# A change to a kernel

A Trainium2 kernel in raw Bass. Each change is traced through the code before it is run; then its result is given, and at the end why.

## The inputs

From the reference program:

~~~python
D_MODEL = 1024
BATCH = 1
SEQ = 512
DEPTH = 2
HEAD_DIM = 64
N_TOK_HEADS = 12
N_KV_HEADS = 3
GQA_GROUP = N_TOK_HEADS // N_KV_HEADS
N_MEM_HEADS = 4
N_MEM = 256
Q_W = N_TOK_HEADS * HEAD_DIM
KV_W = N_KV_HEADS * HEAD_DIM
QM_W = N_MEM_HEADS * HEAD_DIM
IN_W = Q_W + 2 * KV_W + QM_W
MIX_WIDTH = Q_W + QM_W
D_FF = -(-8 * D_MODEL // (3 * 256)) * 256
N_MIXERS = 3
BLOCK = 128
A_RADIUS = 128
C_GROUPS = ((128, 1), (512, 4), (2048, 16))
ROPE_THETA = 500000.0
ROPE_DIMS = HEAD_DIM // 4
AXIAL_THETA = 10000.0
GRID_W = 64
EPS = 1e-6
N_A = (DEPTH + 2) // N_MIXERS
N_B = (DEPTH + 1) // N_MIXERS
ATTN_SCALE = HEAD_DIM ** -0.5
DEPTH_2 = 1
RW_HEADS = 8
RW_HEAD_DIM = 64
RW_DIM = RW_HEADS * RW_HEAD_DIM
W_LORA = 64
A_LORA = 64
G_LORA = 128
GN_EPS = 64e-5
MLA_HEADS = 8
QK_NOPE = 64
QK_ROPE = 32
V_HEAD = 64
Q_LORA = 384
KV_LORA = 256
ROPE_THETA_2 = 10000.0
Q_BLOCK = 128
N_GROUPS = 4
EXPERTS_PER_GROUP = 8
N_EXPERTS = N_GROUPS * EXPERTS_PER_GROUP
TOP_K = 2
D_EXPERT = 256
def setup_inputs(seed=0):
    out = dict(first_inputs(seed))
    for name, value in second_inputs(seed + 1).items():
        if name != "x":
            out[name + "_2"] = value
    return out
def setup_inputs(seed=0):
    import zlib
    import numpy as np
    out = dict(_drawn_inputs(seed))
    spreads = {}
    factors = {'mem_norm_g': 2.865,
     'attn_sink': 8.0,
     'qk_norm_g': 7.762,
     'g_ffn_post': 2.87,
     'mix_norm_g_2': 5.446,
     'rw_w_up_2': 27.824,
     'rw_a0_2': 5.454,
     'rw_k_k_2': 24.824,
     'rw_k_a_2': 3.383,
     'rw_gn_w_2': 46.59,
     'rw_gn_b_2': 55.077,
     'mla_g_qa_2': 8.0,
     'mla_g_kva_2': 7.623,
     'ffn_norm_g_2': 14.521,
     'moe_b_group_2': 38.606,
     'moe_b_router_2': 44.701,
     'final_norm_g_2': 7.788}
    for name, (base, spread) in spreads.items():
        noise = np.random.default_rng([zlib.crc32(name.encode()), seed]).standard_normal(out[name].shape)
        drawn = base * np.exp(spread * noise) if base else spread * noise
        out[name] = __import__('jax').numpy.asarray(drawn.astype(out[name].dtype))
    for name, factor in factors.items():
        out[name] = (out[name] * factor).astype(out[name].dtype)
    return out
~~~

## The kernel

This version passes the check below. Parts that the changes do not touch are left out, as marked.

~~~python
from contextlib import ExitStack, nullcontext
import numpy as np
import concourse.bass as bass
from concourse import mybir
F32 = mybir.dt.float32
I32 = mybir.dt.int32
F32R = mybir.dt.float32r
U32 = mybir.dt.uint32
ALU = mybir.AluOpType
ACT = mybir.ActivationFunctionType
AX = mybir.AxisListType.X
P = 128
NT = 4
S = 512
D = 1024
NB = 24
# ... lines 17 to 23 left out
    parts, at = [], [0]
# ... lines 25 to 49 left out
    up = lambda n: (sc // (2 * n) == tc // (2 * n)) & (sc % (2 * n) < n) & (tc % (2 * n) >= n)
# ... lines 51 to 74 left out
class Count:
# ... lines 76 to 79 left out
    dma_start = indirect_dma_start = wait_ge = then_inc = sem_inc = same
# ... lines 81 to 85 left out
    last = None
# ... lines 87 to 89 left out
        self.sem, self.by, self.step, self.n, self.at = sem, by, step, 0, {}
    def up(self, *name):
        self.n += self.step
        self.at[name] = self.n
        self.by.last = (self.sem, self.n)
        return self.sem, self.step
# ... lines 96 to 98 left out
def build(nc, I, out, hn_scr, y_scr, x_scr, consts):
    with ExitStack() as ctx:
# ... lines 101 to 107 left out
        arena = ctx.enter_context(nc.sbuf_tensor("arena", [P, AR_N], F32))
        ps = [ctx.enter_context(nc.psum_tensor(f"ps{i}", [P, 512], F32))[:, :] for i in range(8)]
        def place(name, col, n, dt=F32):
            assert 0 <= col and col + n <= AR_N, (name, col, n)
            if dt == F32:
                return arena[:, col:col + n]
            return nc.alloc_sbuf_tensor_at(name, [P, n], dt, offset=arena_at + 4 * col)[:, :]
# ... lines 115 to 138 left out
        def small(n):
            stp[0] += n
            assert stp[0] <= 900
            return st[:, stp[0] - n:stp[0]]
        U0 = -(-(st0 + 900) // 8) * 8
# ... lines 144 to 157 left out
        def at(name, col, n):
            assert col + n <= 27648, name
            return place(name, U0 + col, n)
# ... lines 161 to 164 left out
        seat, freed = {}, [None] * 8
        class Turn:
            def __init__(self, ids):
                self.ids, self.n = list(ids), 0
        allb, mainb, sideb = Turn(range(8)), Turn(range(6)), Turn((6, 7))
        def bank(e, key, by, step, of=allb):
            b = of.ids[of.n % len(of.ids)]
            of.n += 1
            if freed[b] is not None:
                e.wait_ge(*freed[b][0][freed[b][1]])
            freed[b] = (by, step)
            key = key if isinstance(key, tuple) else (key,)
            assert key not in seat or not Mark.counting, key
            seat[key] = b
            return ps[b]
        held = lambda *key: ps[seat.get(key, 0) if Mark.counting else seat[key]]
        def mm(e, o, l, r, start, stop):
            return e.matmul(o, l, r, start=start, stop=stop, skip_group_check=True)
# ... lines 183 to 278 left out
        def a_norm_tile(e, tag, i):
            src, nt, D_, scr, g, dst = NORMS[tag]
            e.activation(scr(i), src(i), ACT.Square, scale=float(D_ ** -0.5), accum_out=NS[tag][0][:, i:i + 1]).then_inc(
# ... lines 282 to 325 left out
        def a_split(e, hi, view, *name):
            e.wait_ge(*v_half[name])
            e.activation(view(hi[1]), view(hi[0]), ACT.Copy).then_inc(*a_half.up(*name))
# ... lines 329 to 356 left out
        def a_mkv_bank(e, l, i):
            e.wait_ge(*p_mkv["mkv", l, i])
            bk = held("mkv", l, i)
            e.activation(KM[:, i, :], bk[:, 0:256], ACT.Copy).then_inc(*a_mkv.up("km", l, i))
            e.activation(VM[:, i, :], bk[:, 256:512], ACT.Copy).then_inc(*a_mkv.up("vm", l, i))
# ... lines 362 to 380 left out
        def a_mkv_turn(e, l, i, hp):
            e.wait_ge(*p_mkv["kms", l, i, hp])
            e.activation(KMS[:, :, 2 * hp:2 * hp + 2, i * P:(i + 1) * P], held("kms", l, i, hp).rearrange(
                "p (v h q) -> p v h q", v=2, h=2), ACT.Copy).then_inc(*a_mkv.up("kms", l, i, hp))
# ... lines 385 to 547 left out
        def a_qkv_bank(e, l, i, c):
            c0, n = CHUNKS[c]
            e.wait_ge(*p_qkv["qkv", l, i, c])
            e.activation(QKV[:, i, c0:c0 + n], held("qkv", l, i, c)[:, 0:n], ACT.Copy).then_inc(*a_qkv.up("out", l, i, c))
# ... lines 552 to 576 left out
        def v_head_norm(e, i):
# ... lines 578 to 586 left out
            e.tensor_scalar(ms, ms, 1 / 64.0, eps6, ALU.mult, ALU.add).then_inc(*v_qkv.up("mean", i))
# ... lines 588 to 603 left out
        def a_head_root(e, i):
            ms = TM[:, 0:15]
            e.wait_ge(*v_qkv["mean", i])
# ... lines 607 to 701 left out
        def a_divisors(e, u, last):
# ... lines 703 to 705 left out
            e.activation(RDEN, held("r", u["name"])[:, 0:256], ACT.Copy).then_inc(*a_att.up("r", u["name"]))
        def turned(u, k):
            return p_att[("turned", u["name"]) if k == u["n"] // P - 1 else ("t", u["name"], k)]
        def a_turns(e, u, old):
            if old:
                e.wait_ge(*p_att["pv", old])
            for k in range(u["n"] // P):
                if not on_vec(k):
                    e.wait_ge(*turned(u, k))
                    e.activation(u["pt"][:, k, :], held("t", u["name"], k), ACT.Copy).then_inc(*a_att.up("pt", u["name"], k))
# ... lines 716 to 740 left out
        def v_out(e, u):
            e.wait_ge(*p_att["pv", u["name"]])
            e.wait_ge(*a_att["r", u["name"]])
            two = lambda ap: ap[:, 0:256].rearrange("p (m q) -> p m q", m=2)
            e.tensor_tensor(u["o"], two(held("o", u["name"])), two(RDEN), ALU.mult).then_inc(*v_att.up("o", u["name"]))
# ... lines 746 to 781 left out
        def a_prepare(e, l, g, i):
# ... lines 783 to 786 left out
            e.activation(QST[:, gb, :, i * P:(i + 1) * P], held("q", l, g, i).rearrange("p (h q) -> p h q", h=4),
                         ACT.Copy).then_inc(*a_att.up("q", l, g, i))
            if g < 3:
                e.wait_ge(*p_att["k", l, g, i])
                e.activation(KST[:, gb, :, i * P:(i + 1) * P], held("k", l, g, i)[:, 0:256].rearrange(
                    "p (v q) -> p v q", v=2), ACT.Copy).then_inc(*a_att.up("k", l, g, i))
# ... lines 793 to 936 left out
        def a_post_step(e, tag, i):
# ... lines 938 to 943 left out
            if i and z["split"]:
                hi = z["split"][0]
                for x in ((), (), (), range(NT))[i - 1] if tag == ("dn", 1) else (i - 1,):
                    e.wait_ge(*v_half[(*tag, x)])
                    e.activation(tile_of(x)(hi[1]), tile_of(x)(hi[0]), ACT.Copy).then_inc(*a_half.up(*tag, x))
# ... lines 949 to 1016 left out
        def a_o_high(e, l, i):
            e.wait_ge(*v_half["O", l, i])
            e.activation(tile_of(i)(T16r), tile_of(i)(T16f), ACT.Copy).then_inc(*a_half.up("O", l, i))
        def a_wo(e, l):
# ... lines 1021 to 1024 left out
            for k in range(4):
                e.wait_ge(*v_half["W", l, k])
                e.activation(WOH[l][k][1], WOH[l][k][0], ACT.Copy).then_inc(*a_half.up("W", l, k))
# ... lines 1028 to 1267 left out
        def a_columns(e):
            first = a_rows(e, 0)
            seen = 0
            for s4, (c0, nc_) in enumerate(ZC):
                for q in range(nc_):
# ... lines 1273 to 1281 left out
                    e.activation(ZI[:, c % 2, 1:513], held("z", c), ACT.Copy).then_inc(*a_z.up("zi", c))
# ... lines 1283 to 1362 left out
        def a_rows(e, j):
# ... lines 1364 to 1371 left out
            e.activation(T5, k0_, ACT.Copy, scale=gcol("rw_k_k_2")[:, js]).then_inc(*a_rw.up("kk1", j))
# ... lines 1373 to 1418 left out
            e.scalar_tensor_tensor(ARt[:, :, 0:128], v4(T0), -1.0, v4(T5), ALU.mult, ALU.mult).then_inc(*v_rw.up("at", j))
# ... lines 1420 to 1439 left out
        def p_group_norm(e, j):
            e.wait_ge(*v_rw["y", j, 1])
            bk = bank(e, ("mean", j), v_rw, ("yc", j), sideb)
            mm(e, bk, k_("bmean"), y_, True, True).then_inc(*p_rw.up("mean", j))
# ... lines 1444 to 1465 left out
        def v_group_norm(e, j):
            BON = SETS[j % 2][3]
            yield 1
            e.wait_ge(*p_rw["mean", j])
            e.tensor_tensor(yc, y_, held("mean", j), ALU.subtract).then_inc(*v_rw.up("yc", j))
# ... lines 1471 to 1527 left out
        def a_front(e, j):
# ... lines 1529 to 1531 left out
            for x, dst in enumerate((VT[j % 2], Kt, Bt)):
                e.wait_ge(*p_rw["T", j, x])
                e.activation(dst, v4(held("T", j, x)), ACT.Copy).then_inc(*a_rw.up("T", j, x))
# ... lines 1535 to 1537 left out
            e.activation(AU.rearrange("p (h m) n -> p m h n", h=2)[:, :, :, 0:64], halves_of(held("T", j, 3)), ACT.Copy).then_inc(
# ... lines 1539 to 1541 left out
            e.activation(AU[:, :, 64:128], i8(held("us", j)), ACT.Copy).then_inc(*a_rw.up("us", j))
# ... lines 1543 to 1571 left out
        def p_middle(e, j):
# ... lines 1573 to 1609 left out
            eb_ = [bank(e, ("e", j, cc), v_rw, ("e", j, cc), mainb) for cc in range(2)]
            for two in pairs:
                for cc, cr in enumerate(SIDES):
                    for it in two:
                        m, hh, hs = item(it)
                        mm(e, eb_[cc][hs, m * 64:m * 64 + 64], Kt[cr, m, hs], Vt[cr, m, hs], m == 0, False)
            fb = [bank(e, ("f", j, cc), v_rw, ("f", j, cc), mainb) for cc in range(2)]
            e.wait_ge(*a_rw["pp", j, 1])
            for two in pairs:
                for cc, cr in enumerate(SIDES):
                    for it in two:
# ... lines 1621 to 1624 left out
            for two in pairs:
                for cc, cr in enumerate(SIDES):
                    for it in two:
# ... lines 1628 to 1630 left out
            qb = [bank(e, ("q2", j, cc), v_rw, ("q2", j, cc), mainb) for cc in range(2)]
            for two in pairs:
                for cc, cr in enumerate(SIDES):
                    for it in two:
# ... lines 1635 to 1637 left out
            yb = [bank(e, ("out", j, cc), v_rw, ("y", j, cc), sideb) for cc in range(2)]
            for two in pairs:
                for cc, cr in enumerate(SIDES):
                    for it in two:
                        m, hh, hs = item(it)
                        mm(e, yb[cc][hs, m * 64:m * 64 + 64], PP[cr, it, 64:128], GM[cr, it, 64:128], m == 0, False)
                for cc, cr in enumerate(SIDES):
                    for it in two:
# ... lines 1646 to 1648 left out
        def a_middle(e, j):
            for lv in range(5):
                for q in range(2):
                    e.wait_ge(*p_rw["t1", j, lv, q])
                    e.activation(T1b[:, 4 * q:4 * q + 4, :], held("t1", j, lv, q)[:, 0:256].rearrange("p (i n) -> p i n", i=4),
                                 ACT.Copy).then_inc(*a_rw.up("t1", j, lv, q))
# ... lines 1655 to 1657 left out
            for q in range(2):
                e.wait_ge(*p_rw["pp", j, q])
                e.activation(PP[:, 4 * q:4 * q + 4, :], v4(held("pp", j, q)), ACT.Copy).then_inc(*a_rw.up("pp", j, q))
# ... lines 1661 to 1663 left out
        def v_middle(e, j):
            ARt, KH, BH, BON, Wc = SETS[j % 2]
            m4 = lambda ap: ap[:, 0:256].rearrange("p (m n) -> p m n", m=4)
            for lv, n in enumerate(LEVELS):
# ... lines 1668 to 1690 left out
            for cc, cr in enumerate(SIDES):
# ... lines 1692 to 1703 left out
        def p_scan(e, j):
            of, beside = mainb, iter(())
            if j == 3:
                p_gate(e, j, mainb)
                first = seat["gate", j] + 1
                assert first < 6
                of = Turn([b for b in range(6) if b not in (first - 1, first)])
                beside = p_cq_first(e, Turn([first]))
# ... lines 1712 to 1720 left out
            for _ in beside:
# ... lines 1722 to 1724 left out
            for two in pairs:
                for cc, cr in enumerate(SIDES):
                    for it in two:
# ... lines 1728 to 1734 left out
        def a_scan(e, j):
            for _ in range(7):
                yield
        def v_scan(e, j):
# ... lines 1739 to 1747 left out
            for _ in beside:
# ... lines 1749 to 1754 left out
        def g_masks(e, j):
            GM = GMS[j % 2]
            for lv, n in enumerate(LEVELS):
# ... lines 1758 to 1766 left out
        def together(main, other):
            for _ in main:
                next(other, None)
            for _ in other:
                pass
        def recurrence(e, front, middle, scan, group_norm, rows):
            for _ in front(e, 0):
# ... lines 1774 to 1791 left out
        posf = small(4)
# ... lines 1793 to 1795 left out
        def v_angles(e):
# ... lines 1797 to 1810 left out
            e.tensor_scalar(nn, ang, float(1 / (2 * np.pi)), None, ALU.mult).then_inc(*mk)
# ... lines 1812 to 1819 left out
            c2 = float(np.float32(np.round((2 * np.pi - c1) * 2 ** 20) / 2 ** 20))
            c3 = float(2 * np.pi - c1 - c2)
# ... lines 1822 to 1836 left out
            e.tensor_scalar(nn, nn, -1.0, float(np.pi / 2), ALU.mult, ALU.add).then_inc(*mk)
# ... lines 1838 to 1890 left out
        def a_latent(e, other):
# ... lines 1892 to 1894 left out
            for name, dst, n in (("cq", CQ, 384), ("ck", CK, 288)):
                for i in range(NT):
                    if i % 2 == 0:
                        e.wait_ge(*p_la[name, i])
                        e.activation(dst[:, i, :], held(name, i)[:, 0:n], ACT.Copy).then_inc(*a_la.up(name, i))
# ... lines 1900 to 1907 left out
            for i in range(NT):
                e.wait_ge(*p_la["qu", i, 0])
                e.activation(QS[:, i, 0:4, :], held("qu", i, 0)[:, 0:384].rearrange("p (h d) -> p h d", h=4),
                             ACT.Copy).then_inc(*a_la.up("qu", i, 0))
            for i in range(NT):
                for h in range(2):
                    e.wait_ge(*p_la["kv", i, h])
                    b4 = held("kv", i, h).rearrange("p (h d) -> p h d", h=4)
                    e.activation(KF[:, i, 4 * h:4 * h + 4, 0:64], b4[:, :, 0:64], ACT.Copy).then_inc(*a_la.up("k", i, h))
                    e.activation(VV[:, i, 4 * h:4 * h + 4, :], b4[:, :, 64:128], ACT.Copy).then_inc(*a_la.up("v", i, h))
            for q in range(4):
                a_split(e, GX, chunk(1024 * q), "gx", q)
            for g in range(2):
                for s, dst in ((0, QTh), (1, KTh)):
                    for h in (0, 2):
                        e.wait_ge(*p_la["hT", g, s, h])
                        e.activation(dst[0:96, h, :], held("hT", g, s, h)[0:96, :], ACT.Copy).then_inc(
# ... lines 1925 to 1970 left out
        MH, ML = both("MH", U0 + 2048, 4096), both("ML", U0 + 8832, 4096)
        MT = k3(ML[0])
        HN = [at("HN0", 25600, 1024), PB2, at("HN2", 24576, 1024), at("HN3", 12928, 1024)]
        ms_n, rs_n = small(4), small(4)
        YLO = (both("YRL", U0, 2048), both("YML", U0 + 6272, 2048))
        YHI = [[both(f"YH{br}{k}", c, 512) for k, c in enumerate(cs)] for br, cs in enumerate((
            (U0 + 26624, U0 + 27136, U0 + 27648, U0 + 8320), (U0 + 26112, U0 + 24576, U0 + 25088, U0 + 25600)))]
# ... lines 1978 to 2112 left out
        def v_out_stage(e):
# ... lines 2114 to 2116 left out
            for h in range(2):
                if h == 0:
                    v_take(e, OUTJ(1), 4096)
                for i in range(NT):
# ... lines 2121 to 2123 left out
                    if h:
# ... lines 2125 to 2128 left out
                        e.tensor_scalar(ms_n[:, c], ms_n[:, c], eps6, None, ALU.add).then_inc(*v_ou.up("mean", i))
# ... lines 2130 to 2144 left out
        def a_keep(e, i):
            e.wait_ge(*v_ou["hn", i])
            e.dma_start(hn_scr.rearrange("(i p) d -> p i d", p=P)[:, i, :], HN[i]).then_inc(*d_hn.up("out", i))
        p_ro, v_ro, a_ro = mark("router_bank", pe), mark("router_step", vec), mark("router_exp", act)
# ... lines 2149 to 2160 left out
        CNT, XN, XEND, XSTA = [rbuf(1, 32) for _ in range(4)]
        OHP, OHB = at("OHP", 12928, 1024).rearrange("p (q i n) -> p q i n", q=2, i=4), rbuf(1, 192, 2, 4)
        C7, X7, XB = rbuf(1, 224), rbuf(1, 56).rearrange("p (j n) -> p j n", n=7), rbuf(1, 512)
        PS2, SQ2, G2, ISX, XB2, HX, HM, CM, CX, PRT, SLT = [rbuf(1, 8) for _ in range(11)]
        assert rp[0] <= 1408 and rp[1] <= 2560
        q4 = lambda ap: ap.rearrange("p (q i) -> p q i", q=2)
        ng, sg, gg, e2, w1, w2, dn = [small(4) for _ in range(7)]
# ... lines 2168 to 2174 stand in the diff
            e.wait_ge(*v_ou["h", i, 1])
            for k in range(8):
                t = mm(e, bk[:, 0:36], HT[:, k, i * P:(i + 1) * P], rw[:, k, :], k == 0, k == 7)
            t.then_inc(*p_ro.up("lg", i))
        def v_choose(e, i):
# ... lines 2180 to 2192 left out
            e.max_index(I8[:, i, :].bitcast(U32), M8[:, i, :], GL[:, i, :]).then_inc(*m)
            e.tensor_scalar(ng[:, c], M8[:, i, 0:1], -1.0, None, ALU.mult).then_inc(*v_ro.up("ng", i))
            m = go()
            e.tensor_copy(F8[:, i, :], I8[:, i, :].bitcast(U32)).then_inc(*m)
            m = go()
            e.tensor_scalar(OG[:, i, :], i4_, F8[:, i, 0:1], None, ALU.is_equal).then_inc(*m)
            m = go()
            e.tensor_scalar(OM[:, i, :], OG[:, i, :], 1.0, -NEG, ALU.subtract, ALU.mult).then_inc(*m)
            e.tensor_tensor(g8(FMk[:, i, :]), g8(LG[:, i, :]), OG[:, i, :].unsqueeze(2).broadcast_to((P, 4, 8)),
                            ALU.mult).then_inc(*v_ro.up("own", i))
# ... lines 2203 to 2208 left out
            e.max_index(J8[:, i, :].bitcast(U32), N8[:, i, :], FMk[:, i, :]).then_inc(*m)
            m = go()
            e.tensor_copy(q4(K2)[:, :, i], J8[:, i, 0:2].bitcast(U32)).then_inc(*m)
            e.wait_ge(*vec.last)
            for q in range(2):
                e.tensor_scalar(OH[:, q, i, :], i32_, K2[:, 4 * q + i:4 * q + i + 1], None, ALU.is_equal).then_inc(
# ... lines 2215 to 2236 left out
        def v_numbers(e, part, c0, n, read):
            cs = slice(c0, c0 + n)
            e.wait_ge(*p_ro[part])
            e.tensor_scalar(IDX[:, cs].bitcast(U32), held(part)[:, 0:n], 1024.0, None, ALU.add).then_inc(*v_ro.up("rows", c0))
# ... lines 2241 to 2245 left out
            e.tensor_scalar(YIX[:, cs].bitcast(U32), YPL[:, cs], k_("tokid")[:, 0:1], 1024.0, ALU.add, ALU.add).then_inc(
# ... lines 2247 to 2254 left out
        def v_router(e):
# ... lines 2256 to 2263 left out
            two = lambda ap: ap.unsqueeze(1).broadcast_to((P, 2, 4, 32))
            every = lambda ap: ap.unsqueeze(1).unsqueeze(1).broadcast_to((P, 2, 4, 32))
            of = lambda ap, q, n: q4(ap)[:, q].unsqueeze(2).broadcast_to((P, NT, n))
            def one_hot(part, q, c0, n, block):
                m = go("block", part, q)
                e.tensor_tensor(OHB[:, q, :, c0:c0 + n], k_("iota")[:, c0:c0 + n].unsqueeze(1).broadcast_to((P, NT, n)),
                                of(block, q, n), ALU.is_equal).then_inc(*m)
# ... lines 2271 to 2273 left out
            def one_hot_place(part, q, place_):
                e.tensor_tensor(OHP[:, q], k_("iota").unsqueeze(1).broadcast_to((P, NT, P)), of(place_, q, P),
                                ALU.is_equal).then_inc(*v_ro.up("ohp", part, q))
# ... lines 2277 to 2280 left out
            e.tensor_tensor(TQ, OH, two(pos), ALU.mult).then_inc(*v_ro.up("own_pos"))
# ... lines 2282 to 2298 left out
            e.tensor_tensor(c7, CNT.unsqueeze(2).broadcast_to((P, 32, 7)), seven.unsqueeze(1).broadcast_to((P, 32, 7)),
                            ALU.is_gt).then_inc(*v_ro.up("over"))
# ... lines 2301 to 2314 left out
            e.tensor_tensor(PRT, PS2, G2, ALU.subtract).then_inc(*v_ro.up("within"))
# ... lines 2316 to 2320 left out
            e.scalar_tensor_tensor(CX, HX, -8.0, XB2, ALU.mult, ALU.add).then_inc(*m)
            e.tensor_tensor(HX, HX, HM, ALU.subtract).then_inc(*v_ro.up("hd"))
            m = go()
            e.scalar_tensor_tensor(CX, CX, 16.0, CM, ALU.add, ALU.subtract).then_inc(*m)
            e.tensor_tensor(HX, HX, ISX, ALU.mult).then_inc(*v_ro.up("hi"))
            m = go()
            e.tensor_tensor(CX, CX, ISX, ALU.mult).then_inc(*m)
            e.tensor_tensor(PRT, PRT, HX, ALU.add).then_inc(*v_ro.up("p1"))
            m = go()
            e.tensor_tensor(CX, CX, CM, ALU.add).then_inc(*m)
            e.tensor_tensor(PRT, PRT, HM, ALU.add).then_inc(*v_ro.up("p2"))
            m = go("place")
            e.tensor_scalar(PRT, PRT, 64.0, None, ALU.mult).then_inc(*m)
            for q in range(2):
                one_hot("more", q, 16, 8, CX)
            e.wait_ge(*p_ro["idx"])
            for q in range(2):
                one_hot_place("more", q, PRT)
        def v_router_end(e):
            def go(*name):
# ... lines 2341 to 2347 stand in the diff
                            k_("iota")[0:1, 0:NX].unsqueeze(2).broadcast_to((1, NX, 32)), ALU.is_le).then_inc(*v_ro.up("xb"))
# ... lines 2349 to 2359 stand in the diff
            e.reciprocal(gg, sg).then_inc(*v_ro.up("gg"))
            e.wait_ge(*a_ro["e2"])
            e.tensor_scalar(w1, e2, 1.0, None, ALU.add).then_inc(*v_ro.up("w1"))
            m = go()
            e.reciprocal(w1, w1).then_inc(*m)
            m = go()
            e.tensor_tensor(w1, w1, gg, ALU.mult).then_inc(*m)
            m = go("w")
# ... lines 2368 to 2374 stand in the diff
        RING, LAST = 6, 15
        d_gu = [mark(f"gate_up{i}_in", queue, 16) for i in range(RING)]
        d_dn = [mark(f"down{i}_in", queue, 16) for i in range(RING)]
        d_gat = [mark(f"rows{i}_in", queue, 16) for i in range(2)]
        d_y = [mark(f"block{i}_out", queue, 16) for i in range(2)]
        d_half = {(n, x): mark(f"block{n}_gate_up{x}_second_in", queue, 16) for n in (LAST - 1, LAST) for x in range(2)}
        WGU = [place("GU0", 16384, 4096), place("GU1", 8192, 4096), at("GU2", 20480, 4096),
               at("GU3", 15360, 4096), place("GU4", 12288, 4096), HTf]
        WDN = [at(f"DN{x}", c, 2048) for x, c in enumerate((0, 6272, 2048, 4096, 8320, 10368))]
        XG = [at("XG0", 25600, 1024), PB2]
        YB = [place("YB0", top + P + 2048, 1024), at("YB1", 24576, 1024)]
        XTm = [place(f"XTm{q}", top + P + 1024 * q, 1024).rearrange("p (k t) -> p k t", k=8) for q in range(2)]
        assert CONST["ident"] == (0, P) and P + 3072 <= NCONST
        ACTB, THm = [[at(f"{n}{q}", c + 256 * q, 256) for q in range(2)] for n, c in (("ACTB", 12928), ("THm", 13952))]
        AT_ = [at(f"AT{q}", 13440 + 256 * q, 256).rearrange("p (k t) -> p k t", k=2) for q in range(2)]
# ... lines 2390 to 2397 stand in the diff
        def expert_weights(e, w, n, x):
            if n < 16:
                return w[expert_of(n, x)].rearrange("(p k) n -> p k n", p=P)
            j = n - 16 + 8 * x
            r = e.value_load(ebi[0:1, j:j + 1].bitcast(I32), min_val=0, max_val=31)
            return w[bass.ds(r, 1), :, :].rearrange("o (p k) n -> p (o k) n", p=P)
        def s_gate_up(e, u):
            if u >= RING:
                e.wait_ge(*p_mo["up", (u - RING) // 2])
            if u // 2 in (LAST - 1, LAST):
# ... lines 2408 to 2415 left out
        def s_down(e, u):
            if u >= RING:
                e.wait_ge(*p_mo["down", (u - RING) // 2])
            e.dma_start(WDN[u % RING].rearrange("p (k n) -> p k n", k=2), expert_weights(e, Wdn, u // 2, u % 2)).then_inc(
                *d_dn[u % RING].up(u))
        def s_first_experts(e):
# ... lines 2422 to 2435 left out
            e.wait_ge(*d_gat[0][0])
# ... lines 2437 to 2441 left out
        def s_experts(e, n):
            for m in [n + 1] if n not in (15, NB - 1) else []:
# ... lines 2444 to 2446 left out
                for x in range(2) if m in (LAST - 1, LAST) else ():
                    s_gate_up_half(e, 2 * m + x, 1, d_half[m, x].up("in"))
            for m in {LAST - 3: (n, n + 1), LAST - 2: (n + 1,), LAST - 1: ()}.get(n, (n,)):
# ... lines 2450 to 2452 left out
        def s_more_experts(e, n):
            if n == 16:
                for u in (32, 33):
                    s_gate_up(e, u)
# ... lines 2457 to 2472 stand in the diff
        def v_expert_x(e, n):
            for hf in range(2):
                e.wait_ge(*p_mo["xT", n, hf])
                e.tensor_tensor(XTm[n % 2][:, 4 * hf:4 * hf + 4, :], k4(held("xT", n, hf)),
                                fg[:, 4 * hf:4 * hf + 4].unsqueeze(2).broadcast_to((P, 4, P)), ALU.mult).then_inc(
                    *v_mo.up("xT", n, hf))
# ... lines 2479 to 2510 stand in the diff
            e.wait_ge(*v_mo["xT", n, 1])
            for k in range(8):
                for x in range(2):
                    if n in (LAST - 1, LAST) and k == 4:
                        e.wait_ge(*d_half[n, x]["in"])
# ... lines 2516 to 2538 stand in the diff
            t.then_inc(*p_mo.up("aT", n))
            w = [WDN[(2 * n + x) % RING].rearrange("p (k n) -> p k n", k=2) for x in range(2)]
# ... lines 2541 to 2547 stand in the diff
                        t = mm(e, bk[HALF[x], :], aT[:, k, HALF[x]], w[x][:, k, 512 * h:512 * h + 512], k == 0, k == 1)
                t.then_inc(*p_mo.up(*(("down", n) if h else ("y", n))))
        def a_expert_down(e, n):
            e.wait_ge(*p_mo["aT", n])
            e.activation(AT_[n % 2], held("aT", n)[:, 0:256].rearrange("p (k t) -> p k t", k=2), ACT.Copy).then_inc(
                *a_mo.up("aT", n))
            if n == LAST:
                e.wait_ge(*p_mo["y", n])
                e.activation(YL[0], held("y", n, 0), ACT.Copy).then_inc(*a_mo.up("y", n, 0))
                e.wait_ge(*p_mo["down", n])
# ... lines 2558 to 2581 stand in the diff
            for n in range(n0, min(n0 + 4, n1)):
                rows and rows(e, n)
            x and x(e, n0)
            up and up(e, n0)
            x and x(e, n0 + 1)
            for n in range(n0, n1):
                downs_first = n in (LAST - 2, LAST - 1)
# ... lines 2589 to 2600 left out
        def experts(e, own, ends=(), **parts):
            blocks(e, 0, 16, **parts)
            for m in own:
# ... lines 2604 to 2607 left out
            with e.If(count < 1):
                for m in ends:
                    e.wait_ge(m.sem, m.n)
                for m in own:
                    e.wait_ge(*m["first"])
                    e.sem_inc(m.sem, m.at.get(("last",), 0) - m.at["first",])
            with e.If(count > 0):
                blocks(e, 16, NB, **parts)
                for m in ends:
                    e.wait_ge(m.sem, m.n)
            for m in own:
# ... lines 2619 to 2622 left out
        out_v = out[0].rearrange("(i p) d -> p i d", p=P)
        ms_f, rs_f = small(4), small(4)
        def g_back(e):
            for i in range(NT):
                for q in range(2):
# ... lines 2628 to 2639 stand in the diff
                e.wait_ge(*a_fin["sq", i])
                e.tensor_scalar(ms_f[:, c], ms_f[:, c], eps6, None, ALU.add).then_inc(*v_fin.up("mean", i))
            def last(i):
                e.wait_ge(*g_pow["final", i])
                e.scalar_tensor_tensor(X[:, i], X[:, i], rs_f[:, i:i + 1], ROW, ALU.mult, ALU.mult).then_inc(
                    *v_fin.up("out", i))
            def gathered(i):
                for q in range(2):
                    e.wait_ge(*d_back[2 * i + q]["in"])
                    if q:
                        e.wait_ge(*v_fin["y1", i])
                    e.scalar_tensor_tensor(X[:, i], YG[2 * i + q], WM[:, 4 * q + i:4 * q + i + 1], X[:, i], ALU.mult,
                                           ALU.add).then_inc(*v_fin.up(("y1", "y2")[q], i))
            def on_chip(i):
                e.wait_ge(*v_fin["y2", i])
                for h in range(2):
                    c = slice(512 * h, 512 * h + 512)
                    e.wait_ge(*p_fin["y3", h, i])
                    e.tensor_tensor(X[:, i, c], X[:, i, c], held("fin", h, i), ALU.add).then_inc(*v_fin.up("y3", h, i))
            gathered(0)
            gathered(1)
            on_chip(0)
            gathered(2)
# ... lines 2663 to 2677 stand in the diff
                e.wait_ge(*v_fin["y3", 1, i])
                e.activation(YG[2 * i + 1], X[:, i], ACT.Square, scale=1 / 32.0, accum_out=ms_f[:, i:i + 1]).then_inc(
                    *a_fin.up("sq", i))
        def g_final(e):
            for i in range(NT):
                g_root(e, ms_f[:, i:i + 1], rs_f[:, i:i + 1], v_fin["mean", i], "final", i)
        def sync(e):
# ... lines 2685 to 2718 left out
            for j in range(WOJ(0, 0), len(jobs)):
                load(e, j)
                if j in range(GUJ(0, 3), GUJ(0, 9)):
                    b = 4 * (j - GUJ(0, 3))
                    e.dma_start(y_scr[b * P:(b + 4) * P, :], I["x"][0]).then_inc(*d_fill.up("all"))
# ... lines 2724 to 2738 left out
            for i in range(NT):
                e.wait_ge(*v_fin["out", i])
# ... lines 2741 to 2743 left out
        def tensor(e):
# ... lines 2745 to 2756 left out
            allb.n = seat["gate", 3] + 2
# ... lines 2758 to 2761 left out
            experts(e, (p_mo,), x=p_expert_x, up=p_expert_up, down=p_expert_down)
            p_final(e)
        def vector(e):
# ... lines 2765 to 2782 left out
            experts(e, (v_mo,), x=v_expert_x, up=v_expert_up, down=v_expert_down)
            v_final(e)
        def scalar(e):
# ... lines 2786 to 2806 left out
            experts(e, (a_mo,), up=a_expert_up, down=a_expert_down)
            a_final(e)
        def gpsimd(e):
# ... lines 2810 to 2823 left out
            for i in range(NT):
                g_root(e, ms_n[:, i:i + 1], rs_n[:, i:i + 1], v_ou["mean", i], "hn", i)
# ... lines 2826 to 2828 left out
            experts(e, (), d_y, rows=g_rows, down=g_expert_out)
            g_back(e)
            g_final(e)
        programs = (tensor, vector, scalar, gpsimd, sync)
        def begin(counting):
            Mark.counting = counting
            for m in marks:
# ... lines 2836 to 2843 stand in the diff
            program(Count())
        begin(False)
        block = ctx.enter_context(nc.Block())
        block.sync(sync)
        block.tensor(tensor)
# ... lines 2849 to 2857 left out
def kernel(**inputs):
# ... lines 2859 to 2869 left out
    out = nc.dram_tensor("out_0", (1, S, D), F32, kind="ExternalOutput").ap()
    hn_scr = nc.dram_tensor("hn_scr", (S, D), F32).ap()
    y_scr = nc.dram_tensor("y_scr", (NB * P, D), F32).ap()
    x_scr = nc.dram_tensor("x_scr", (S, D), F32).ap()
    build(nc, aps, out, hn_scr, y_scr, x_scr, consts)
    r = run_bass_kernel_spmd(nc, [arrays], core_ids=[0])
    return r.results[0]["out_0"]
~~~

## The check

Each version is built for the chip and then run in the instruction-level simulator with its race detector on. The run must end, and the outputs must be finite and agree with the reference within bounds. A version can fail by a data race, a semaphore race, a deadlock, NaN or inf, wrong values, a read of memory that it has not written, or a refusal by the build. The simulator fills memory that was never written with NaN and refuses most reads of bytes that still belong to an earlier tile. The race detector takes semaphore waits and drains, with what follows from them, as order. Queue order serves between TensorE's matmuls and transposes, except in the row-tile case below; on another engine it does not order a compute instruction's write after an earlier compute instruction's read, whatever the distance. It also counts as data races, when nothing orders them, two engines on one PSUM bank and 32-partition quadrant, reads included; two matmuls from different row tiles of one tiling mode into one bank and quadrant; and two Pool instructions in which different Q7 cores both read or both write the same 16 partitions, the cores being counted from each operand's start partition. A wait on an engine's compute instruction covers its earlier compute instructions. Most reads of SBUF or PSUM bytes last written under another tensor's name are refused, padding included.

## Change 1, to the kernel above

~~~diff
--- before.py
+++ after.py
@@ -2168,7 +2168,8 @@
         slotu = small(8)
         IDX, YPL, YIX = small(24), small(24), small(24)
         PLM, PAST = small(8), small(8)
-        FL, PL, WM = small(8), small(8), small(8)
+        FL, PL = [[small(8) for _ in range(2)] for _ in range(2)]
+        WM, EL = small(8), [small(8) for _ in range(2)]
         ebf, ebi = small(16), small(24)
         def p_logits(e, i):
             bk = bank(e, ("lg", i), v_ro, ("lg", i))
@@ -2341,7 +2342,10 @@
                 e.wait_ge(*vec.last)
                 return v_ro.up(*name)
             e.scalar_tensor_tensor(SLT, CX, 128.0, PRT, ALU.mult, ALU.add).then_inc(*v_ro.up("place_row"))
-            e.tensor_scalar(FL, CX, float(LAST), None, ALU.is_equal).then_inc(*v_ro.up("in_last"))
+            for x in range(2):
+                e.tensor_scalar(FL[x], CX, float(LAST - 1 + x), None, ALU.is_equal).then_inc(*v_ro.up("in_last", x))
+            e.tensor_scalar(EL[0], CX, float(LAST - 1), None, ALU.is_lt).then_inc(*v_ro.up("lower"))
+            e.tensor_scalar(EL[1], CX, float(LAST), None, ALU.is_gt).then_inc(*v_ro.up("higher"))
             e.tensor_copy(NUM, k_("iota")).then_inc(*v_ro.up("numbers"))
             XB3 = XB[0:1, :].rearrange("p (b n) -> p b n", b=NX)
             e.tensor_tensor(XB3, XEND[0:1, :].unsqueeze(1).broadcast_to((1, NX, 32)),
@@ -2349,11 +2353,14 @@
             m = go()
             e.tensor_copy(slotu.bitcast(U32), SLT).then_inc(*m)
             e.tensor_reduce(ebf[0:1, 0:NX], XB3, AX, ALU.add).then_inc(*v_ro.up("xe"))
-            e.tensor_scalar(PL, FL, -65536.0, 65536.0, ALU.mult, ALU.add).then_inc(*v_ro.up("not_in_last"))
+            for x in range(2):
+                e.tensor_scalar(PL[x], FL[x], -65536.0, 65536.0, ALU.mult, ALU.add).then_inc(*v_ro.up("not_in_last", x))
             m = go()
             e.tensor_scalar(ebf[0:1, 0:NX], ebf[0:1, 0:NX], 31.0, None, ALU.min).then_inc(*m)
             e.tensor_copy(ebi[0:1, NX:NX + 1].bitcast(I32), XEND[0:1, 31:32]).then_inc(*v_ro.up("count"))
-            e.tensor_tensor(PL, PL, PRT, ALU.add).then_inc(*v_ro.up("place_in_last"))
+            for x in range(2):
+                e.tensor_tensor(PL[x], PL[x], PRT, ALU.add).then_inc(*v_ro.up("place_in_last", x))
+            e.tensor_tensor(EL[0], EL[0], EL[1], ALU.add).then_inc(*v_ro.up("elsewhere"))
             m = go("eb")
             e.tensor_copy(ebi[0:1, 0:NX].bitcast(I32), ebf[0:1, 0:NX]).then_inc(*m)
             e.wait_ge(*a_ro["eg", 3])
@@ -2368,7 +2375,7 @@
             e.tensor_tensor(w2, w1, e2, ALU.mult).then_inc(*m)
             e.wait_ge(*vec.last)
             for q, w in enumerate((w1, w2)):
-                e.scalar_tensor_tensor(WM[:, 4 * q:4 * q + 4], FL[:, 4 * q:4 * q + 4], 1.0, w, ALU.is_lt, ALU.mult).then_inc(
+                e.tensor_tensor(WM[:, 4 * q:4 * q + 4], EL[0][:, 4 * q:4 * q + 4], w, ALU.mult).then_inc(
                     *v_ro.up("w_but_last", q))
         p_fin, v_fin, a_fin = mark("final_bank", pe), mark("final_step", vec), mark("final_squared", act)
         p_mo, v_mo, a_mo = mark("moe_bank", pe), mark("moe_step", vec), mark("moe_moved", act)
@@ -2390,8 +2397,11 @@
         YL = [place("YL0", U0 + 27648, 512), at("YL1", 14464, 512)]
         NUM = at("NUM", 15232, P)
         OHL = [ap.rearrange("p (i n) -> p i n", i=4) for ap in YL]
-        WL = [place(f"WLB{q}", U0 + c, 256).rearrange("p (i t) -> p i t", i=2) for q, c in enumerate((28160, 14976))]
-        y_two_before = lambda n: 13 if n == 17 else n - 2
+        WL = [[ap.rearrange("p (i t) -> p i t", i=2) for ap in two] for two in (
+            (XG[0][:, 0:256], XG[0][:, 256:512]), (place("WLB0", U0 + 28160, 256), at("WLB1", 14976, 256)))]
+        YS = ((YB[0][:, 0:512], YB[0][:, 512:1024]), YL)
+        par = lambda n: n % 2 if n < 16 else 1
+        y_last = lambda n: n - 2 if n < 16 else 13 if n == 16 else n - 1
         Wgu, Wdn = I["moe_w_gu_2"][0], I["moe_w_down_2"][0]
         HALF = (slice(0, 64), slice(64, 128))
         expert_of = lambda n, x: n + 16 * x
@@ -2457,16 +2467,16 @@
             s_experts(e, n)
         def g_rows(e, n):
             if n >= 2:
-                e.wait_ge(*p_mo["xT", n - 2, 1])
+                e.wait_ge(*p_mo["xT", n - 2 if n < 16 else n - 1, 1])
             if n == 16:
                 e.wait_ge(*v_ro["rows", 16])
-            e.indirect_dma_start(XG[n % 2], None, hn_scr, bass.IndirectOffsetOnAxis(ap=IDX[:, n:n + 1].bitcast(U32), axis=0),
-                                 bounds_check=S - 1, oob_is_err=False).then_inc(*d_gat[n % 2].up(n))
+            e.indirect_dma_start(XG[par(n)], None, hn_scr, bass.IndirectOffsetOnAxis(ap=IDX[:, n:n + 1].bitcast(U32), axis=0),
+                                 bounds_check=S - 1, oob_is_err=False).then_inc(*d_gat[par(n)].up(n))
         def p_expert_x(e, n):
-            xg = XG[n % 2]
+            xg = XG[par(n)]
             for hf in range(2):
-                bk = bank(e, ("xT", n, hf), v_mo, ("xT", n, hf))
-                e.wait_ge(*d_gat[n % 2][n])
+                bk = bank(e, ("xT", n, hf), v_mo, ("xT", n, hf), of_block(n))
+                e.wait_ge(*d_gat[par(n)][n])
                 for k in range(4):
                     t = tr(e, bk[:, k * P:(k + 1) * P], xg.rearrange("p (q k) -> p k q", k=8)[:, 4 * hf + k, :])
                 t.then_inc(*p_mo.up("xT", n, hf))
@@ -2479,32 +2489,36 @@
             if n == 0:
                 v_router_end(e)
                 v_numbers(e, "more", 16, 8, "more_unused")
-            if n == 4:
-                v_last_places(e)
-        def v_last_places(e):
+            if n in (4, 8):
+                v_last_places(e, 1 if n == 4 else 0)
+        few = Turn(range(8))
+        of_block = lambda n: allb if n < 16 else few
+        def v_last_places(e, x):
             e.wait_ge(*v_ro["w_but_last", 1])
+            if x == 0:
+                e.wait_ge(*p_fin["places", 1])
             for q, w in enumerate((w1, w2)):
                 for i in range(NT):
-                    e.tensor_scalar(OHL[q][:, i], NUM, PL[:, 4 * q + i:4 * q + i + 1], w[:, i:i + 1], ALU.is_equal,
-                                    ALU.mult).then_inc(*v_fin.up("own", q, i))
-        def p_last_places(e):
-            bk = bank(e, ("places",), a_fin, ("places", 1))
-            e.wait_ge(*v_fin["own", 1, 3])
+                    e.tensor_scalar(OHL[q][:, i], NUM, PL[x][:, 4 * q + i:4 * q + i + 1], w[:, i:i + 1], ALU.is_equal,
+                                    ALU.mult).then_inc(*v_fin.up("own", x, q, i))
+        def p_last_places(e, x):
+            bk = bank(e, ("places", x), a_fin, ("places", x, 1))
+            e.wait_ge(*v_fin["own", x, 1, 3])
             for i in range(NT):
                 for q in range(2):
                     t = mm(e, bk[:, i * P:(i + 1) * P], OHL[q][:, i], ident, q == 0, q == 1)
-            t.then_inc(*p_fin.up("places"))
-        def a_last_places(e):
-            e.wait_ge(*p_fin["places"])
+            t.then_inc(*p_fin.up("places", x))
+        def a_last_places(e, x):
+            e.wait_ge(*p_fin["places", x])
             for q in range(2):
-                e.activation(WL[q], held("places")[:, 256 * q:256 * q + 256].rearrange("p (i t) -> p i t", i=2),
-                             ACT.Copy).then_inc(*a_fin.up("places", q))
+                e.activation(WL[x][q], held("places", x)[:, 256 * q:256 * q + 256].rearrange("p (i t) -> p i t", i=2),
+                             ACT.Copy).then_inc(*a_fin.up("places", x, q))
         def p_expert_up(e, n):
             if n == 0:
                 p_places(e, "more", 16, 8, "more_unused")
-            if n == 6:
-                p_last_places(e)
-            bk = bank(e, ("up", n), v_mo, ("a", n))
+            if n in (6, LAST - 1):
+                p_last_places(e, 1 if n == 6 else 0)
+            bk = bank(e, ("up", n), v_mo, ("a", n), of_block(n))
             w = [WGU[(2 * n + x) % RING].rearrange("p (k n) -> p k n", k=8) for x in range(2)]
             for u in (2 * n, 2 * n + 1):
                 e.wait_ge(*d_gu[u % RING][u])
@@ -2516,23 +2530,36 @@
                     t = mm(e, bk[HALF[x], :], XTm[n % 2][:, k, HALF[x]], w[x][:, k, :], k == 0, k == 7)
             t.then_inc(*p_mo.up("up", n))
         def a_expert_up(e, n):
+            if n == LAST - 1:
+                a_last_places(e, 0)
             e.wait_ge(*p_mo["up", n])
             if n == 0:
                 e.wait_ge(*a_ro["e2"])
             e.activation(THm[n % 2], held("up", n)[:, 0:256], ACT.Tanh, scale=0.5).then_inc(*a_mo.up("tanh", n))
             if n == 6:
-                a_last_places(e)
+                a_last_places(e, 1)
         def v_expert_up(e, n):
             th, a, bk = THm[n % 2], ACTB[n % 2], held("up", n)
             e.wait_ge(*a_mo["tanh", n])
             e.scalar_tensor_tensor(th, th, 1.0, bk[:, 0:256], ALU.add, ALU.mult).then_inc(*v_mo.up("silu", n))
             e.wait_ge(*vec.last)
             e.scalar_tensor_tensor(a, th, 0.5, bk[:, 256:512], ALU.mult, ALU.mult).then_inc(*v_mo.up("a", n))
+        def p_own(e, x, i):
+            e.wait_ge(*a_fin["places", x, 1])
+            for h in range(2):
+                bk = held("fin", h, i) if x else bank(e, ("fin", h, i), v_fin, ("y3", h, i))
+                e.wait_ge(*(a_mo if x or h == 0 else v_mo)["y", LAST - 1 + x, h])
+                t = mm(e, bk, WL[x][i // 2][:, i % 2], YS[x][h], x == 0, x == 1)
+                if x:
+                    t.then_inc(*p_fin.up("y3", h, i))
         def p_expert_down(e, n):
             a, aT = ACTB[n % 2], AT_[n % 2]
-            if n in (LAST - 1, LAST):
+            if n == LAST - 1:
                 p_unread(e, 8)
-            bk = bank(e, ("aT", n), a_mo, ("aT", n))
+            if n == LAST:
+                p_own(e, 0, 0)
+                few.ids = [b for b in few.ids if b not in (seat["fin", 0, 0], seat["fin", 1, 0])]
+            bk = bank(e, ("aT", n), a_mo, ("aT", n), of_block(n))
             e.wait_ge(*v_mo["a", n])
             for k in range(2):
                 t = tr(e, bk[:, k * P:(k + 1) * P], a.rearrange("p (q k) -> p k q", k=2)[:, k, :])
@@ -2541,7 +2568,7 @@
             for u in (2 * n, 2 * n + 1):
                 e.wait_ge(*d_dn[u % RING][u])
             for h in range(2):
-                bk = bank(e, ("y", n, h), *((v_mo if h and n != LAST else a_mo), ("y", n, h)))
+                bk = bank(e, ("y", n, h), *((v_mo if h and n != LAST else a_mo), ("y", n, h)), of_block(n))
                 e.wait_ge(*a_mo["aT", n])
                 for k in range(2):
                     for x in range(2):
@@ -2558,24 +2585,24 @@
                 e.activation(YL[1], held("y", n, 1), ACT.Copy).then_inc(*a_mo.up("y", n, 1))
                 return
             if n >= 2:
-                e.wait_ge(*d_y[n % 2][y_two_before(n)])
+                e.wait_ge(*d_y[par(n)][y_last(n)])
             e.wait_ge(*p_mo["y", n])
-            e.activation(YB[n % 2][:, 0:512], held("y", n, 0), ACT.Copy).then_inc(*a_mo.up("y", n, 0))
+            e.activation(YB[par(n)][:, 0:512], held("y", n, 0), ACT.Copy).then_inc(*a_mo.up("y", n, 0))
         def g_expert_out(e, n):
-            if n == LAST:
+            if n in (LAST - 1, LAST):
                 return
             e.wait_ge(*v_ro["y_place", 0 if n < 16 else 16])
             e.wait_ge(*a_mo["y", n, 0])
             e.wait_ge(*v_mo["y", n, 1])
-            e.indirect_dma_start(y_scr, bass.IndirectOffsetOnAxis(ap=YIX[:, n:n + 1].bitcast(U32), axis=0), YB[n % 2], None,
-                                 bounds_check=NB * P - 1, oob_is_err=False).then_inc(*d_y[n % 2].up(n))
+            e.indirect_dma_start(y_scr, bass.IndirectOffsetOnAxis(ap=YIX[:, n:n + 1].bitcast(U32), axis=0), YB[par(n)], None,
+                                 bounds_check=NB * P - 1, oob_is_err=False).then_inc(*d_y[par(n)].up(n))
         def v_expert_down(e, n):
             if n == LAST:
                 return
             if n >= 2:
-                e.wait_ge(*d_y[n % 2][y_two_before(n)])
+                e.wait_ge(*d_y[par(n)][y_last(n)])
             e.wait_ge(*p_mo["down", n])
-            e.tensor_copy(YB[n % 2][:, 512:1024], held("y", n, 1)).then_inc(*v_mo.up("y", n, 1))
+            e.tensor_copy(YB[par(n)][:, 512:1024], held("y", n, 1)).then_inc(*v_mo.up("y", n, 1))
         def blocks(e, n0, n1, x=None, up=None, down=None, rows=None, expert=None):
             for n in range(n0, n1):
                 expert and expert(e, n)
@@ -2628,12 +2655,12 @@
                     e.indirect_dma_start(YG[2 * i + q], None, y_scr, bass.IndirectOffsetOnAxis(
                         ap=slotu[:, 4 * q + i:4 * q + i + 1].bitcast(U32), axis=0)).then_inc(*d_back[2 * i + q].up("in"))
         def p_final(e):
-            e.wait_ge(*a_fin["places", 1])
-            for i in range(NT):
-                for h in range(2):
-                    bk = bank(e, ("fin", h, i), v_fin, ("y3", h, i))
-                    e.wait_ge(*a_mo["y", LAST, h])
-                    mm(e, bk, WL[i // 2][:, i % 2], YL[h], True, True).then_inc(*p_fin.up("y3", h, i))
+            p_own(e, 0, 1)
+            p_own(e, 1, 0)
+            p_own(e, 1, 1)
+            for i in (2, 3):
+                p_own(e, 0, i)
+                p_own(e, 1, i)
         def v_final(e):
             def mean(i):
                 c = slice(i, i + 1)
@@ -2663,15 +2690,15 @@
             on_chip(1)
             e.wait_ge(*d_row["final"])
             mean(0)
+            gathered(3)
             last(0)
-            gathered(3)
             on_chip(2)
             mean(1)
-            last(1)
             on_chip(3)
             mean(2)
+            last(1)
+            mean(3)
             last(2)
-            mean(3)
             last(3)
         def a_final(e):
             for i in range(NT):
@@ -2836,8 +2863,9 @@
                 m.n = 0
             for o in (pe, vec, act, pool, queue):
                 o.last = None
-            for t in (allb, mainb, sideb):
+            for t in (allb, mainb, sideb, few):
                 t.n = 0
+            few.ids = list(range(8))
             freed[:] = [None] * 8
         begin(True)
         for program in programs:
~~~

### Trace

1. The hunks in order.
- `FL`, `PL` become pairs of `small(8)`; `EL` is a new pair.
- `v_router_end` writes `FL[x]`, `EL[0]`, `EL[1]`, `PL[x]`; `WM` = `EL[0]`·w.
- `WL[0]` lies in `XG[0][:, 0:512]`, `WL[1]` is the old pair; `YS[0]` is `YB[0]`; new `par`, `y_last`.
- `g_rows`, `p_expert_x`: slot `par(n)`, a changed wait for n ≥ 16, bank order `of_block(n)`.
- `v_last_places`, `p_last_places`, `a_last_places` run for x=1 (n=4, 6, 6) and x=0 (n=8, 14, 14).
- New `p_own`; `p_own(e, 0, 0)` at block 15; `few.ids` drops two banks; `p_unread` runs only at n=14.
- Block 14 is no longer scattered; `p_final`, `v_final` are reordered; `begin` resets `few`.

2. Space in `small`. The added amount is 8+8+16 = 32 floats against `assert stp[0] <= 900`. The earlier calls are left out, so the total cannot be formed.

3. VectorE neighbours in `v_router_end`. `FL[x]`, `EL[0]`, `EL[1]` are written before the first `m = go()`, which does `e.wait_ge(*vec.last)`. `PL[x]` reads `FL[x]` after that wait. `PL[x] + PRT` and `EL[0] + EL[1]` follow the next `go()`. `WM` reads `EL[0]` after `e.wait_ge(*vec.last)`. `EL[0]` ends as 1 for CX < 14 or CX > 15, which excludes blocks 14 and 15. The operands are fp32 SBUF with immediates, legal on VectorE.

4. Does the second filling of `OHL` overwrite data still being read? At n=8 VectorE writes `OHL` for x=0 after `e.wait_ge(*p_fin["places", 1])`, the last matmul of x=1 issued at up(6). The Trainium skill, "PSUM — Partial Sum Buffer", states that matmuls complete in program order, so that wait covers all eight reads. `OHL` aliases `YL`, written by ScalarE at down(15). ScalarE earlier waited `p_fin["places", 0]` in `a_last_places(e, 0)`, and that orders the `YL` write after the reads.

5. Does `WL[0]` land in `XG[0]` too early? ScalarE writes it at up(14) after `p_fin["places", 0]`. From `x(n0)`, `up(n0)`, `x(n0 + 1)` the x step runs ahead of up, so the xT(14) transposes precede `p_last_places(e, 0)` on TensorE, and the wait covers them. Those transposes waited `d_gat[0][14]`, so the gather has landed. For n ≥ 16 `par(n)` is 1, and nothing touches `XG[0]` again. The write and the read use the same name `XG0`. The loop body, lines 2589 to 2600, is left out.

6. Gathers with one slot. n=16 waits xT(15), the last reader of `XG[1]`; n=17 waits xT(16), and so on to n=23 waiting xT(22). Pool issues rows 16 to 19 first; TensorE must pass x(16), up(16), x(17), up(17), x(18) without any `g_expert_out`. TensorE waits on VectorE and ScalarE steps only, and those meet `d_y[1][16]` first at down(17). Whether x(18) needs a bank held by y(17) depends on the unseen order; with x running ahead of up, x(18) is issued before down(17). Each gather on `d_gat[1]` follows the transposes that waited on the one before, so one DMA is in flight per semaphore.

7. `YB` and `d_y`. n=14 waits `d_y[0][12]`, writes `YB[0]`, and is never scattered. n=15 returns before any `d_y` wait. n=16 waits `d_y[1][13]`, n=17 waits `d_y[1][16]`, n=23 waits `d_y[1][22]`; every key exists. `p_own(e, 0, i)` reads `YB[0]` after `a_mo["y", 14, 0]` and `v_mo["y", 14, 1]`, its two writers. The y_scr rows of block 14 are now read with weight 0: NaN would survive that, but the fill writes `I["x"][0]` into rows b·128 to (b+4)·128 for six jobs, b = 0 to 20, all 24 blocks. The wait on `d_fill` is in left-out lines.

8. The banks from block 14 on. Numbering from ("places", 0) = s, with x one block ahead and `downs_first` true for 13 and 14, the printed allocations after it include up(14), aT/y/y of 14, up(15). At down(15): fin(0,0) = f, fin(1,0) = f+1, aT(15) = f+2, y(15,0) = f+3, y(15,1) = f+4. The bank f was last used eight allocations earlier by a block-13/14/15 step whose readers do not depend on the final stage, so its `freed` wait can be met.

9. `p_final` continues `allb`. `p_own(e, 0, 1)` takes f+5, f+6, earlier used by steps before down(15). `p_own(e, 1, 0)` and `(1, 1)` accumulate with `start` False into held banks; each bank carries a single group over all 512 columns, and `few` excludes f and f+1, so no other `start` clears their bits. i=2 takes f+7 and f+8 = f, whose `freed` is `v_fin["y3", 0, 0]`; `on_chip(0)` needs only `p_fin["y3", h, 0]`, already issued. i=3 takes f+1 (waits `v_fin["y3", 1, 0]`) and f+2. VectorE runs `on_chip` 0, 1, 2, 3 in the same order as TensorE raises them. No cycle forms.

10. The `If` and `freed`. Blocks 16 to 23 allocate from six banks and overwrite `freed[b]` with marks of `v_mo` and `a_mo`. `p_final` then waits on those. In the `count < 1` branch TensorE, VectorE and ScalarE each do `e.wait_ge(*m["first"])` and `sem_inc` up to "last", so the waits are met once VectorE or ScalarE has finished its block-15 work. Does `p_own(e, 1, 0)` see `YL`? It waits `a_mo["y", 15, h]`, a value at or below "first". Is a bank reused while its block-15 reader still runs? A bank last read by ScalarE but with `freed` pointing at a late `v_mo` mark is the danger. Bank f+2 held aT(15), whose copy TensorE waited on before y(15). Banks f+5, f+6, f+7 held earlier steps: y(14) copies, waited in `p_own(e, 0, 0)` at h=0 and h=1, and up(15), covered through `v_mo["a", 15]`. The y(15) banks f+3, f+4 are not reallocated by the six new fin banks. The skipped branch stays ordered.

11. Counting pass. `held("fin", h, i)` for x=1 uses seats set by TensorE itself; `few.ids` is rebuilt in `begin`, and `seat["fin", 0, 0]` is set just before it is read. The keys ("places", x) and ("fin", h, i) are each allocated once, so the `assert key not in seat` holds. The body of `p_unread` is left out; one call is dropped and its waits, if any, cannot be listed.

12. `v_final`. `last(0)` still follows `mean(0)` and waits `g_pow["final", 0]`; `mean(3)` follows `on_chip(3)`; `last(1)` to `last(3)` each come after their `mean`. `gathered(3)` moved ahead of `last(0)` touches `X[:, 3]` only, and `on_chip(3)` waits `v_fin["y2", 3]`. ScalarE and Pool handle i in rising order, matching.

13. Weighing. No printed line shows a fault. The riskiest new access is ScalarE's write of `WL[0]` over `XG[0]`, closed by `e.wait_ge(*p_fin["places", x])` behind the xT(14) transposes. Next come the open groups in banks f and f+1, protected by the `few.ids` line. Unknowns remain in the 900 limit of `small` and the block order. The version is expected to pass.

Verdict before the run: it passes the check (chance of passing: 70 in 100).

### Result

The version passed the check. It also gave the right result on a Trainium2 chip.

## Why change 1 passed

A near version failed with a data race:

~~~text
RaceCondition: Single-core race (core 0)
WRITE(arena) without proper synchronization with prior op READ(arena) which is DVE instruction #1894, but this WRITE is only synchronized with DVE instructions through #1891.
Prior Instruction I-16440 : DVE TensorScalarPtr out=[dt.float32@arena_set+24660:[[53200, 128], [1, 8]]] in=[dt.float32@arena_set+24644:[[53200, 128], [1, 8]], -65536, 65536] op0=AluOpType.mult reverse0=False op1=AluOpType.add reverse1=False apply_transpose=False is_tensor_scalar_addr=False is_scalar_tensor_tensor=False is_tensor_tensor_scan=False negate_second_output=False  update:S[router_step]++1
[cut]
~~~

From that version to this one:

~~~diff
--- before.py
+++ after.py
@@ -2170,5 +2170,5 @@
         PLM, PAST = small(8), small(8)
         FL, PL = [[small(8) for _ in range(2)] for _ in range(2)]
-        WM = small(8)
+        WM, EL = small(8), [small(8) for _ in range(2)]
         ebf, ebi = small(16), small(24)
         def p_logits(e, i):
@@ -2345,4 +2345,6 @@
             for x in range(2):
                 e.tensor_scalar(FL[x], CX, float(LAST - 1 + x), None, ALU.is_equal).then_inc(*v_ro.up("in_last", x))
+            e.tensor_scalar(EL[0], CX, float(LAST - 1), None, ALU.is_lt).then_inc(*v_ro.up("lower"))
+            e.tensor_scalar(EL[1], CX, float(LAST), None, ALU.is_gt).then_inc(*v_ro.up("higher"))
             e.tensor_copy(NUM, k_("iota")).then_inc(*v_ro.up("numbers"))
             XB3 = XB[0:1, :].rearrange("p (b n) -> p b n", b=NX)
@@ -2354,6 +2356,4 @@
             for x in range(2):
                 e.tensor_scalar(PL[x], FL[x], -65536.0, 65536.0, ALU.mult, ALU.add).then_inc(*v_ro.up("not_in_last", x))
-            e.tensor_scalar(FL[0], CX, float(LAST - 1), None, ALU.is_lt).then_inc(*v_ro.up("lower"))
-            e.tensor_scalar(FL[1], CX, float(LAST), None, ALU.is_gt).then_inc(*v_ro.up("higher"))
             m = go()
             e.tensor_scalar(ebf[0:1, 0:NX], ebf[0:1, 0:NX], 31.0, None, ALU.min).then_inc(*m)
@@ -2361,5 +2361,5 @@
             for x in range(2):
                 e.tensor_tensor(PL[x], PL[x], PRT, ALU.add).then_inc(*v_ro.up("place_in_last", x))
-            e.tensor_tensor(FL[0], FL[0], FL[1], ALU.add).then_inc(*v_ro.up("elsewhere"))
+            e.tensor_tensor(EL[0], EL[0], EL[1], ALU.add).then_inc(*v_ro.up("elsewhere"))
             m = go("eb")
             e.tensor_copy(ebi[0:1, 0:NX].bitcast(I32), ebf[0:1, 0:NX]).then_inc(*m)
@@ -2376,5 +2376,5 @@
             e.wait_ge(*vec.last)
             for q, w in enumerate((w1, w2)):
-                e.tensor_tensor(WM[:, 4 * q:4 * q + 4], FL[0][:, 4 * q:4 * q + 4], w, ALU.mult).then_inc(
+                e.tensor_tensor(WM[:, 4 * q:4 * q + 4], EL[0][:, 4 * q:4 * q + 4], w, ALU.mult).then_inc(
                     *v_ro.up("w_but_last", q))
         p_fin, v_fin, a_fin = mark("final_bank", pe), mark("final_step", vec), mark("final_squared", act)
~~~

The change needs a mask for "neither block 14 nor block 15" alongside the flags `FL[x]`. The near version wrote the two comparisons back into `FL[0]` and `FL[1]`, directly after `e.tensor_scalar(PL[x], FL[x], -65536.0, 65536.0, ALU.mult, ALU.add)` and ahead of the next `m = go()`. The message's prior instruction I-16440 is that `PL` step: it has the immediates -65536 and 65536, and its input at +24644 lies 16 floats below its output at +24660, which is the distance from `FL[x]` to `PL[x]`. The reader is DVE #1894, while the write is synchronized only through #1891. The write's text is cut. Counting on from #1891 as the last instruction before the `go()` wait, the `slotu` copy is #1892, the `tensor_reduce` is #1893 and the `PL[0]` step that reads `FL[0]` is #1894; the next write of `FL[0]` in that version is `e.tensor_scalar(FL[0], CX, float(LAST - 1), None, ALU.is_lt)`.

The deciding rule is the check's, borne out by the message: off TensorE, queue order does not order a compute instruction's write after an earlier compute instruction's read. The Trainium skill, "VectorE: DVE Perf Modes", measures stale reads after a write on the same engine; it does not settle write-after-read.

This version gives the masks their own buffers, `EL`. In `v_router_end` each `FL[x]` is written once. The writes of `EL[0]` and `EL[1]` stand two `go()` waits before `e.tensor_tensor(EL[0], EL[0], EL[1], ALU.add)`, and `WM` reads the sum after `e.wait_ge(*vec.last)`. The run on a Trainium2 chip also gave the right result.

The trace in hindsight. Step 3 went over the deciding lines: every read of `FL[x]`, `PL[x]` and `EL` in `v_router_end` was placed behind a `go()` or `vec.last` wait. It did not name reuse of `FL` as the danger; step 13 ranked `WL[0]` over `XG[0]` as riskiest. The following statements are false against the printed code, none changing the verdict. Step 5 gives the shared name as `XG0`, but `place` returns a slice of `arena` for F32, so the name is `arena`, as in the message. Step 6 says TensorE waits on VectorE and ScalarE steps only, but `p_expert_x` also waits on `d_gat` and `p_expert_up` on `d_gu`. Step 9 says `on_chip(0)` needs only `p_fin["y3", h, 0]`, but it also waits on `v_fin["y2", 0]`, which follows the `d_back` gathers. The pass settles the `small` limit of 900 (step 2), the `d_fill` wait (step 7) and the dropped `p_unread` call (step 11). Steps 5, 6, 8, 9 and 10 rested on the left-out block loop; the previous users given for banks f, f+5, f+6 and f+7 were inferred, not read.

To carry over. When a change adds values derived on VectorE in a short chain, check whether an output overwrites a buffer that an earlier instruction, not covered by a semaphore wait or a drain, still reads. A wait that covers that reader, an explicit drain or a separate buffer keeps such an overwrite safe.
